# A change to a kernel

A Trainium2 kernel in raw Bass for eight cores. Each change is traced through the code before it is run; then its result is given, and at the end why.

## The inputs

From the reference program:

~~~python
D_MODEL = 1024
BATCH = 8
SEQ = 2048
DEPTH = 2
DEC_BATCH = 128
DEC_SEQ = 4
PAST_LEN = 16384
D_PLE = 256
EPS = 1e-6
A_GROUPS = 4
D_A = D_MODEL // 2
A_CH = D_A // A_GROUPS
CHUNK = 128
D_B = D_MODEL // 2
CONV_W = 3
C_GROUPS = 4
D_C = D_MODEL // 2
C_CH = D_C // C_GROUPS
POOL_WINDOWS = (2, 4, 8, 16)
MAX_WIN = 16
N_BRANCH = 3
SPLITS = (D_A, 2 * D_A, 2 * D_A + D_B, 2 * D_A + 2 * D_B, 2 * D_A + 3 * D_B, 2 * D_A + 3 * D_B + D_C)
D_IN_TOTAL = 2 * D_A + 3 * D_B + D_C + N_BRANCH * D_MODEL
D_FF = 2816
def setup_inputs(seed: int = 0) -> dict:
    key = jax.random.key(seed)
    ks = iter(jax.random.split(key, 48))
    def nrm(shape, scale):
        return jax.random.normal(next(ks), shape, jnp.float32) * scale
    def gain(shape):
        return 1.0 + nrm(shape, 0.05)
    L = DEPTH
    return {
        'x_prompt': nrm((BATCH, SEQ, D_MODEL), 1.0),
        'x_sample': nrm((DEC_BATCH, DEC_SEQ, D_MODEL), 1.0),
        'state_conv': nrm((L, DEC_BATCH, CONV_W - 1, D_B), 1.0),
        'state_pool': nrm((L, DEC_BATCH, MAX_WIN - 1, D_C), 1.0),
        'p_prompt': nrm((L, BATCH, SEQ, D_PLE), 1.0),
        'p_sample': nrm((L, DEC_BATCH, DEC_SEQ, D_PLE), 1.0),
        'g_ffn1': gain((L, D_MODEL)),
        'w_ffn1_up': nrm((L, D_MODEL, 2 * D_FF), D_MODEL ** -0.5),
        'w_ffn1_down': nrm((L, D_FF, D_MODEL), D_FF ** -0.5),
        'g_mix': gain((L, D_MODEL)),
        'w_in': nrm((L, D_MODEL, D_IN_TOTAL), D_MODEL ** -0.5),
        'a_ln_g': gain((L, D_A)),
        'a_ln_b': nrm((L, D_A), 0.02),
        'a_ws': nrm((L, A_GROUPS, CHUNK, CHUNK), 0.5 * CHUNK ** -0.5),
        'a_bs': 1.0 + nrm((L, A_GROUPS, CHUNK), 0.1),
        'a_out': nrm((L, D_A, D_MODEL), D_A ** -0.5),
        'b_conv': nrm((L, CONV_W, D_B), CONV_W ** -0.5),
        'b_out': nrm((L, D_B, D_MODEL), D_B ** -0.5),
        'c_w': nrm((L, C_GROUPS, C_CH, C_CH), C_CH ** -0.5),
        'c_scale': 1.0 + nrm((L, D_C), 0.1),
        'c_out': nrm((L, D_C, D_MODEL), D_C ** -0.5),
        'w_o': nrm((L, D_MODEL, D_MODEL), D_MODEL ** -0.5),
        'g_ffn2': gain((L, D_MODEL)),
        'w_ffn2_up': nrm((L, D_MODEL, 2 * D_FF), D_MODEL ** -0.5),
        'w_ffn2_down': nrm((L, D_FF, D_MODEL), D_FF ** -0.5),
        'g_ple': gain((L, D_MODEL)),
        'w_ple_gate': nrm((L, D_MODEL, D_MODEL), D_MODEL ** -0.5),
        'w_ple_proj': nrm((L, D_PLE, D_MODEL), D_PLE ** -0.5),
        'g_final': gain((D_MODEL,)),
    }
~~~

## The kernel

This version passes the check below. Parts that the changes do not touch are left out, as marked.

~~~python
import numpy as np
from contextlib import ExitStack
import concourse.bass as bass
import concourse.mybir as mybir
from concourse.bass_utils import run_bass_kernel_spmd
F32 = mybir.dt.float32
BF16 = mybir.dt.bfloat16
AF = mybir.ActivationFunctionType
ALU = mybir.AluOpType
L = 2
D = 1024
DFF = 2816
NF = DFF // 128
DIN = 6144
EPS = 1e-6
NSLOT = 4
SLOT_EL = 3072
NV = 48
TT = 1088
WARM_FFN, WARM_MIX, WARM_PLE, WARM_NSTAT, WARM_XLD = 50, 70, 60, 30, 15
HEAD = 2
STAT_LAG = 8
G_FFN1, G_MIX, G_FFN2, G_PLE, C_SCALE, B_CONV = 0, 8, 16, 24, 32, 36
MERGED = [16, 17, 18, 19, 20, 21, 0, 1]
GROUPS = [[(0, 512), (512, 512)], [(0, 384), (384, 384), (768, 320)]]
CGROUPS = [[(0, 512, "p"), (512, 512, "p")], [(0, 512, "p"), (512, 512, "p"), (1024, 64, "s")]]
NBLK = [8, 9]
def meeting(c0, n, groups):
    return [i for i, g in enumerate(groups) if g[0] < c0 + n and c0 < g[0] + g[1]]
def block(i):
    return i * 128, (64 if i == 8 else 128)
class Tally:
    def __init__(self):
        self.sems, self.value, self.after, self.make = {}, {}, {}, None
    def restart(self):
        self.value = {}
    def sem(self, name):
        if name not in self.sems:
            self.sems[name] = self.make(name)
        return self.sems[name]
    def tick(self, name, *key, by=1):
        self.value[name] = self.value.get(name, 0) + by
        self.after[name, key] = self.value[name]
        return self.sem(name), by
    def land(self, name, *key):
        return self.tick(name, *key, by=16)
    def done(self, name, *key):
        return self.sem(name), self.after.get((name, key), 1)
class Ring:
    def __init__(self):
        self.turn, self.held, self.at = 0, {}, {}
    def take(self, among, key, freed_by):
        i = among[self.turn % len(among)]
        self.turn += 1
        self.at[key] = (i, self.held.get(i))
        self.held[i] = freed_by
    def peek(self, among):
        i = among[self.turn % len(among)]
        return i, self.held.get(i)
class CountingWalk:
    def matmul(self, *a, **k):
        return self
    transpose = activation = tensor_tensor = tensor_scalar = scalar_tensor_tensor = matmul
    tensor_copy = memset = affine_select = dma_start = wait_ge = then_inc = matmul
class Waits:
    def __init__(self, e):
        self.e, self.seen = e, {}
    def wait_ge(self, sem, n):
        if self.seen.get(sem.num, 0) < n:
            self.seen[sem.num] = n
            self.e.wait_ge(sem, n)
def build_nc():
    nc = bass.Bass("TRN2", target_bir_lowering=False)
    def din(name, shape):
        return nc.dram_tensor(name, list(shape), F32, kind="ExternalInput").ap()
    def dout(name, shape):
        return nc.dram_tensor(name, list(shape), F32, kind="ExternalOutput").ap()
    xp = din("xp", [2048, D]); xs = din("xs", [64, D])
    sconv = din("sconv", [L, 32, 512]); spool = din("spool", [L, 240, 512])
# ... lines 80 to 94 left out
    T = Tally()
    tick, land, done = T.tick, T.land, T.done
    banks_ring, ringA, ringB, ringP = Ring(), Ring(), Ring(), Ring()
    bank_at, tmpA_at, tmpB_at, pooled_at = banks_ring.at, ringA.at, ringB.at, ringP.at
    slabs, slot_of, place_of = {}, {}, []
    def plan_slabs(t, l):
        def ffn(w):
            for f in range(NF):
                slabs["up", t, l, w, f] = [(w_up[w][l, :, f * 128:(f + 1) * 128], 8, 128),
                                           (w_up[w][l, :, DFF + f * 128:DFF + (f + 1) * 128], 8, 128)]
            for d in range(8):
                slabs["down", t, l, w, d] = [(w_dn[w][l, :, d * 128:(d + 1) * 128], NF, 128)]
        ffn(0)
        for s in range(2):
            slabs["u", t, l, s] = [(w_in[l, :, s * 256:(s + 1) * 256], 8, 256)]
        for s in range(2):
            slabs["v", t, l, s] = [(w_in[l, :, 512 + s * 256:512 + (s + 1) * 256], 8, 256)]
        for j in range(4):
            slabs["conv", t, l, j] = [(w_in[l, :, o + j * 128:o + (j + 1) * 128], 8, 128) for o in (1536, 2048, 1024)]
        for s in range(2):
            slabs["xc", t, l, s] = [(w_in[l, :, 2560 + s * 256:2560 + (s + 1) * 256], 8, 256)]
        for dp in range(4):
            slabs["out", t, l, dp] = [(o[l, :, dp * 256:(dp + 1) * 256], 4, 256) for o in (a_out, b_out, c_out)]
            for d in (2 * dp, 2 * dp + 1):
                slabs["gate", t, l, d] = [(w_in[l, :, 3072 + br * 1024 + d * 128:3072 + br * 1024 + (d + 1) * 128], 8, 128)
                                          for br in range(3)]
        for s in range(4):
            slabs["wo", t, l, s] = [(w_o[l, :, s * 256:(s + 1) * 256], 8, 256)]
        ffn(1)
        for hf in range(2):
            slabs["pp", t, l, hf] = [(w_pp[l, :, hf * 512:(hf + 1) * 512], 2, 512)]
            for s in (2 * hf, 2 * hf + 1):
                slabs["pg", t, l, s] = [(w_pg[l, :, s * 256:(s + 1) * 256], 8, 256)]
    for t in range(2):
        for l in range(L):
            plan_slabs(t, l)
    slab_order = list(slabs)
    steps = []
    stage_turn = [0]
    stage_hold = [("ws_cast",), ("bd_cast",)]
    def free_slab(key, event):
        if len(place_of) < len(slab_order):
            nxt = slab_order[len(place_of)]
            place_of.append(nxt)
            slot_of[nxt] = slot_of[key]
            steps.append(("load", nxt, event))
    def schedule():
        add = steps.append
        lag = []
        add(("setup",))
        for s in range(NSLOT):
            k = slab_order[s]
            place_of.append(k)
            slot_of[k] = s
            add(("load", k, None))
        for t in range(2):
            G, C = GROUPS[t], CGROUPS[t]
            ng = len(G)
            rot = list(range(8 - ng))
            def bank(key, freed_by, rot=rot):
                banks_ring.take(rot, key, freed_by)
            def warm(n, rot=rot):
                add(("warm", n) + banks_ring.peek(rot))
            def after_x(n, d, g, t=t):
                add(("sq", t, n, d, g))
                lag.append(("stat", t, n, d, g))
                if len(lag) > STAT_LAG:
                    add(lag.pop(0))
            def flush():
                while lag:
                    add(lag.pop(0))
            def norm(n, t=t, ng=ng):
                for g in range(ng):
                    if n == 0:
                        add(("sq0", t, g))
                        warm(WARM_NSTAT)
                        add(("stat0", t, g))
                    add(("rstd", t, n, g))
                    add(("apply", t, n, g))
            def ffn(l, w, t=t, ng=ng):
                n = 4 * l + 2 * w
                norm(n)
                warm(WARM_FFN)
                def up(f, g):
                    k = (t, l, w, f, g)
                    bank(("up_g",) + k, ("silu",) + k)
                    bank(("up_u",) + k, ("act",) + k)
                    ringA.take([0, 1], ("silu",) + k, ("act",) + k)
                    add(("up",) + k)
                for g in range(ng):
                    for f in range(HEAD):
                        up(f, g)
                for f in range(HEAD):
                    free_slab(("up", t, l, w, f), ("up_u", t, l, w, HEAD - 1, ng - 1))
                for f in range(HEAD, NF):
                    for g in range(ng):
                        up(f, g)
                    free_slab(("up", t, l, w, f), ("up_u", t, l, w, f, ng - 1))
                p_left = list(range(NBLK[t])) if w == 0 else []
                def pload():
                    i = p_left.pop(0)
                    bank(("ptr", t, l, i), ("pcopy", t, l, i))
                    add(("pload", t, l, i))
                for d in range(8):
                    for g in range(ng):
                        k = (t, l, w, d, g)
                        bank(("down",) + k, ("res",) + k)
                        add(("down",) + k)
                        after_x(n + 1, d, g)
                    free_slab(("down", t, l, w, d), ("down", t, l, w, d, ng - 1))
                    if p_left:
                        pload()
                while p_left:
                    pload()
                flush()
            def mixer(l, t=t, ng=ng):
                norm(4 * l + 1)
                warm(WARM_MIX)
                if t == 1:
                    for k in range(3):
                        bank(("sttr", l, k), ("stcopy", l, k))
                    add(("state", l, stage_hold[0], stage_hold[1]))
                    stage_hold[0], stage_hold[1] = ("sttr", l, 1), ("sttr", l, 2)
                for g in range(ng):
                    for j in range(4):
                        bank(("u", t, l, j, g), ("ugelu", t, l, j, g))
                        add(("u", t, l, j, g))
                for s in range(2):
                    free_slab(("u", t, l, s), ("u", t, l, 3, ng - 1))
                for i in range(NBLK[t]):
                    bank(("v", t, l, i), ("vgelu", t, l, i))
                    ringA.take([0, 1], ("vsq", t, l, i), ("vsq", t, l, i))
                    add(("v", t, l, i))
                for s in range(2):
                    free_slab(("v", t, l, s), ("v", t, l, NBLK[t] - 1))
                add(("vstats", t, l))
                v_left = list(range(NBLK[t]))
                for j in range(4):
                    add(("convh", t, l, j))
                    for c in range(len(C)):
                        k = (t, l, j, c)
                        bank(("cg",) + k, ("ccopy",) + k)
                        bank(("xb",) + k, ("cin",) + k)
                        bank(("bg",) + k, ("ybin",) + k)
                        ringA.take([0, 1], ("ccopy",) + k, ("cin",) + k)
                        ringB.take([0, 1], ("tap",) + k, ("ybin",) + k)
                        add(("conv",) + k)
                        if v_left:
                            add(("vn", t, l, v_left.pop(0)))
                    add(("convs", t, l, j))
                    free_slab(("conv", t, l, j), ("bg", t, l, j, len(C) - 1))
                while v_left:
                    add(("vn", t, l, v_left.pop(0)))
                pc_lag = []
                def pc():
                    k = pc_lag.pop(0)
                    bank(("pc",) + k, ("pcs",) + k)
                    add(("pc",) + k)
                for j in range(4):
                    add(("xch", t, l, j))
                    for c in range(len(C)):
                        k = (t, l, j, c)
                        bank(("xc",) + k, ("xccopy",) + k)
                        ringP.take([0, 1, 2, 3], ("pfin",) + k, ("pc",) + k)
                        add(("xc",) + k)
                        pc_lag.append(k)
                        if len(pc_lag) > 3:
                            pc()
                    add(("xcs", t, l, j))
                    if j % 2:
                        free_slab(("xc", t, l, j // 2), ("xc", t, l, j, len(C) - 1))
                while pc_lag:
                    pc()
                if t == 1:
                    for what in ("trc", "trp"):
                        bank((what, l, 0), (what + "_copy", l))
                        bank((what, l, 1), (what + "_copy", l))
                        add((what, l, stage_hold[1]))
                        stage_hold[1] = (what + "_out", l)
                for c in range(len(C)):
                    for j in range(4):
                        k = (t, l, j, c)
                        bank(("sg",) + k, ("sgb",) + k)
                        ringB.take([0, 1], ("sgb",) + k, ("sgmul",) + k)
                        add(("sgate",) + k)
                for dp in range(4):
                    for d in (2 * dp, 2 * dp + 1):
                        for g in range(ng):
                            ringB.take([0, 1], ("acc", t, l, d, g), ("mg", t, l, d, g, 2))
                            for br in range(3):
                                k = (t, l, d, g, br)
                                bank(("gate",) + k, ("gsig",) + k)
                                bank(("ybr",) + k, ("mgm",) + k)
                                ringA.take([0, 1], ("gsig",) + k, ("mg" if br else "mgm",) + k)
                                add(("merge",) + k)
                        free_slab(("gate", t, l, d), ("ybr", t, l, d, ng - 1, 2))
                    free_slab(("out", t, l, dp), ("ybr", t, l, 2 * dp + 1, ng - 1, 2))
                for d in range(8):
                    for g in range(ng):
                        bank(("wo", t, l, d, g), ("wores", t, l, d, g))
                        add(("wo", t, l, d, g))
                        after_x(4 * l + 2, d, g)
                    if d % 2:
                        free_slab(("wo", t, l, d // 2), ("wo", t, l, d, ng - 1))
                flush()
            def ple(l, t=t, ng=ng):
                norm(4 * l + 3)
                warm(WARM_PLE)
                for s in range(4):
                    for g in range(ng):
                        for d in (2 * s, 2 * s + 1):
                            k = (t, l, d, g)
                            bank(("pg",) + k, ("psig",) + k)
                            bank(("pp",) + k, ("pmul",) + k)
                            ringA.take([0, 1], ("psig",) + k, ("pmul",) + k)
                            ringB.take([0, 1], ("pmul",) + k, ("padd",) + k)
                            add(("ple",) + k)
                            after_x(4 * l + 4, d, g)
                    free_slab(("pg", t, l, s), ("pp", t, l, 2 * s + 1, ng - 1))
                    if s % 2:
                        free_slab(("pp", t, l, s // 2), ("pp", t, l, 2 * s + 1, ng - 1))
                flush()
            for i in range(NBLK[t]):
                si = stage_turn[0] % 2
                stage_turn[0] += 1
                warm(WARM_XLD)
                bank(("xtr", t, i, 0), ("xcpa", t, i))
                bank(("xtr", t, i, 1), ("xcpd", t, i))
                add(("xload", t, i, si, stage_hold[si]))
                stage_hold[si] = ("xtr", t, i, 1)
            for l in range(L):
                ffn(l, 0)
                mixer(l)
                ffn(l, 1)
                ple(l)
            norm(8)
            warm(WARM_FFN)
            for i in range(NBLK[t]):
                si = stage_turn[0] % 2
                stage_turn[0] += 1
                bank(("ytr", t, i, 0), ("ycpa", t, i))
                bank(("ytr", t, i, 1), ("ycpd", t, i))
                add(("ystore", t, i, si, stage_hold[si]))
                stage_hold[si] = (f"yout{si}", t, i)
    schedule()
    assert len(place_of) == len(slab_order)
    with ExitStack() as es:
        def sb(name, shape, dt=F32):
            return es.enter_context(nc.sbuf_tensor("sb_" + name, list(shape), dt))
        xT = sb("xT", [128, 8, TT])
        hT = sb("hT", [128, 8, TT], BF16)
        R = sb("R", [128, 22, TT], BF16)
        vbf = sb("vbf", [128, 9, 512], BF16)
        pT = sb("pT", [128, 2, TT], BF16)
        slots = [sb(f"slot{i}", [128, SLOT_EL], BF16) for i in range(NSLOT)]
        stage = [sb(f"stage{i}", [128, D]) for i in range(2)]
        pstage = [sb(f"pstage{i}", [128, 256]) for i in range(2)]
        tmpA = [sb(f"tmpA{i}", [128, 512]) for i in range(2)]
        tmpB = [sb(f"tmpB{i}", [128, 512]) for i in range(2)]
        msb = sb("ms", [128, 512])
        rstd = sb("rstd", [128, 512])
        cinp = sb("cinp", [128, 2 + 1024])
        cins = sb("cins", [128, 4, 96])
        xcb = sb("xcb", [128, 15 + 1024])
        xcs = sb("xcs", [128, 4, 304])
        lev = [sb(f"lev{i}", [128, 15 + 512]) for i in range(2)]
        pooled = [sb(f"pooled{i}", [128, 512], BF16) for i in range(4)]
        hist_c = sb("hist_c", [128, L, 4, 2])
        hist_p = sb("hist_p", [128, L, 4, 15])
        vs_f = sb("vs_f", [64, 512])
        vstat = sb("vstat", [128, 9, 8])
        vg_s = sb("vg_s", [64, 512])
        vtmp = sb("vtmp", [128, 512])
        ident = sb("ident", [128, 128]); mask = sb("mask", [128, 128])
        ones_bf = sb("ones_bf", [128, 128], BF16)
        scr = sb("scr", [128, 1]); epsb = sb("epsb", [128, 1])
        invcnt = sb("invcnt", [128, 4, 16])
        vec_sb = sb("vec_sb", [128, L * NV + 8])
        wsT_b = sb("wsT_b", [128, L * 4, 128], BF16)
        bd_b = sb("bd_b", [64, L * 4, 64], BF16)
        cw_b = sb("cw_b", [128, L, 4, 128], BF16)
        bias4 = sb("bias4", [128, L, 4 * 128]); biass = sb("biass", [128, L, 4 * 64])
        lng = sb("lng", [128, L, 512]); lnb = sb("lnb", [128, L, 512])
        banks = [es.enter_context(nc.psum_tensor(f"bank{i}", [128, 512], F32)) for i in range(8)]
        T.make = lambda name: es.enter_context(nc.semaphore("s_" + name))
        ones_f = tmpB[0][:, 0:128]
        wsT_f = stage[0][:, :].rearrange("p (g t) -> p g t", t=128)
        bd_f = stage[1][0:64, 0:512].rearrange("p (g t) -> p g t", t=64)
        def slab_views(key):
            out, off = [], 0
            for _, kc, c in slabs[key]:
                out.append(slots[slot_of[key]][:, off:off + kc * c].rearrange("p (k c) -> p k c", c=c))
                off += kc * c
            assert off <= SLOT_EL
            return out
        def slab_in(key):
            return done(f"slab{slot_of[key]}", key)
        def vcol(l, off, c):
            o = l * NV + off + c
            return vec_sb[:, o:o + 1]
        def gain_col(n, c):
            if n == 8:
                return vec_sb[:, L * NV + c:L * NV + c + 1]
            return vcol(n // 4, (G_FFN1, G_MIX, G_FFN2, G_PLE)[n % 4], c)
        def cols(t, g):
            c0, n = GROUPS[t][g]
            return c0, n, slice(c0, c0 + n)
        def stat_bank(g):
            return banks[7 - g]
        def xsrc(t, i):
            return (xs, 64) if i == 8 else (xp[t * 1024 + i * 128:t * 1024 + (i + 1) * 128, :], 128)
        def tensor_program(e):
            w = Waits(e)
            def take(*key):
                b, freed = bank_at[key]
                if freed:
                    w.wait_ge(*done(*freed))
                return banks[b]
            def chain(out, pairs):
                last = None
                for i, (lt, rh) in enumerate(pairs):
                    last = e.matmul(out, lt, rh, start=(i == 0), stop=(i == len(pairs) - 1))
                return last
            for st in steps:
                kind, k = st[0], st[1:]
                if kind == "warm":
                    n, b, freed = k
                    w.wait_ge(*done("consts"))
                    if freed:
                        w.wait_ge(*done(*freed))
                    for _ in range(n):
                        e.matmul(banks[b][:, 0:128], ones_bf[:], ones_bf[:], start=True, stop=True)
                elif kind == "xload":
                    t, i, si, _ = k
                    _, m = block(i)
                    w.wait_ge(*done("ident"))
                    w.wait_ge(*done(f"xin{si}", t, i))
                    for hh in range(2):
                        b = take("xtr", t, i, hh)
                        for c in range(4):
                            last = e.transpose(b[:, c * 128:c * 128 + m], stage[si][:m, (4 * hh + c) * 128:(4 * hh + c + 1) * 128], ident[:m, :m])
                        last.then_inc(*tick("xtr", t, i, hh))
                elif kind == "stat0":
                    t, g = k
                    c0, n, cs = cols(t, g)
                    w.wait_ge(*done("sq0", t, g))
                    chain(stat_bank(g)[:, :n], [(ones_bf[:], hT[:, c, cs]) for c in range(8)]).then_inc(*tick("stat", t, 0, g))
                elif kind == "stat":
                    t, nn, d, g = k
                    c0, n, cs = cols(t, g)
                    w.wait_ge(*done("sq", t, nn, d, g))
                    src = R if nn % 4 == 0 else hT
                    last = e.matmul(stat_bank(g)[:, :n], ones_bf[:], src[:, d, cs], start=(d == 0), stop=(d == 7))
                    if d == 7:
                        last.then_inc(*tick("stat", t, nn, g))
                elif kind == "up":
                    t, l, wh, f, g = k
                    c0, n, cs = cols(t, g)
                    wg, wu = slab_views(("up", t, l, wh, f))
                    w.wait_ge(*slab_in(("up", t, l, wh, f)))
                    w.wait_ge(*done("apply", t, 4 * l + 2 * wh, g))
                    b = take("up_g", *k)
                    chain(b[:, :n], [(wg[:, kk, :], hT[:, kk, cs]) for kk in range(8)]).then_inc(*tick("up_g", *k))
                    b = take("up_u", *k)
                    chain(b[:, :n], [(wu[:, kk, :], hT[:, kk, cs]) for kk in range(8)]).then_inc(*tick("up_u", *k))
                elif kind == "down":
                    t, l, wh, d, g = k
                    c0, n, cs = cols(t, g)
                    wd, = slab_views(("down", t, l, wh, d))
                    w.wait_ge(*slab_in(("down", t, l, wh, d)))
                    w.wait_ge(*done("act", t, l, wh, NF - 1, g))
                    b = take("down", *k)
                    chain(b[:, :n], [(wd[:, kk, :], R[:, kk, cs]) for kk in range(NF)]).then_inc(*tick("down", *k))
                elif kind == "pload":
                    t, l, i = k
                    _, m = block(i)
                    w.wait_ge(*done(f"pin{i % 2}", t, l, i))
                    b = take("ptr", *k)
                    for kk in range(2):
                        last = e.transpose(b[:, kk * 128:kk * 128 + m], pstage[i % 2][:m, kk * 128:(kk + 1) * 128], ident[:m, :m])
                    last.then_inc(*tick("ptr", *k))
                elif kind == "state":
                    l = k[0]
                    w.wait_ge(*done("state", l, 2))
                    for q, (si, c_lo, m) in enumerate(((0, 0, 32), (0, 512, 120), (1, 0, 120))):
                        b = take("sttr", l, q)
                        for j in range(4):
                            last = e.transpose(b[:, j * 128:j * 128 + m], stage[si][:m, c_lo + j * 128:c_lo + (j + 1) * 128], ident[:m, :m])
                        last.then_inc(*tick("sttr", l, q))
                elif kind == "u":
                    t, l, j, g = k
                    c0, n, cs = cols(t, g)
                    wu, = slab_views(("u", t, l, j // 2))
                    w.wait_ge(*slab_in(("u", t, l, j // 2)))
                    w.wait_ge(*done("apply", t, 4 * l + 1, g))
                    b = take("u", *k)
                    o = (j % 2) * 128
                    chain(b[:, :n], [(wu[:, kk, o:o + 128], hT[:, kk, cs]) for kk in range(8)]).then_inc(*tick("u", *k))
                elif kind == "v":
                    t, l, i = k
                    t0, m = block(i)
                    b = take("v", *k)
                    for g in meeting(t0, m, GROUPS[t]):
                        w.wait_ge(*done("apply", t, 4 * l + 1, g))
                    for s in range(2):
# ... lines 500 to 520 left out
                elif kind == "pc":
# ... lines 522 to 525 left out
                    b = take("pc", *k)
                    e.matmul(b[:, :n], cw_b[:, l, j, :], pooled[pooled_at["pfin", t, l, j, c][0]][:, :n], start=True, stop=True).then_inc(*tick("pc", *k))
                elif kind in ("trc", "trp"):
                    l = k[0]
# ... lines 530 to 541 left out
                elif kind == "sgate":
# ... lines 543 to 546 left out
                    if c < 2:
                        for i in range(n // 128):
                            tb = c0 // 128 + i
                            w.wait_ge(*done("vn3", t, l, tb))
                            last = e.matmul(b[:, i * 128:(i + 1) * 128], vbf[:, tb, j * 128:(j + 1) * 128], wsT_b[:, l * 4 + j, :], start=True, stop=True)
                    else:
                        w.wait_ge(*done("vn3", t, l, 8))
                        last = e.matmul(b[:, :64], vbf[:64, 8, j * 128:(j + 1) * 128], bd_b[:, l * 4 + j, :], start=True, stop=True)
                    last.then_inc(*tick("sg", *k))
                elif kind == "merge":
# ... lines 557 to 603 left out
        def scalar_program(e):
            w = Waits(e)
            for st in steps:
                kind, k = st[0], st[1:]
                if kind == "xload":
                    t, i = k[:2]
                    t0, m = block(i)
                    w.wait_ge(*done("xtr", t, i, 0))
                    src = banks[bank_at["xtr", t, i, 0][0]][:, :].rearrange("p (c t) -> p c t", t=128)[:, :, :m]
                    e.activation(out=xT[:, 0:4, t0:t0 + m], in_=src, func=AF.Copy).then_inc(*tick("xcpa", t, i))
                elif kind == "sq0":
# ... lines 615 to 633 left out
                elif kind == "rstd":
                    t, nn, g = k
                    c0, n, cs = cols(t, g)
                    if g == 0 and nn:
                        w.wait_ge(*done("consts"))
                        e.activation(out=scr[:, 0:1], in_=epsb[:, 0:1], func=AF.Ln)
                    w.wait_ge(*done("consts"))
                    w.wait_ge(*done("stat", t, nn, g))
                    if g:
# ... lines 643 to 651 left out
                elif kind == "up":
# ... lines 653 to 656 left out
                    if freed:
                        w.wait_ge(*done(*freed))
                    e.activation(out=tmpA[ti][:, :n], in_=banks[bank_at[("up_g",) + k][0]][:, :n], func=AF.Silu).then_inc(*tick("silu", *k))
                elif kind == "pload":
                    t, l, i = k
                    t0, m = block(i)
                    w.wait_ge(*done("ptr", *k))
                    src = banks[bank_at[("ptr",) + k][0]][:, 0:256].rearrange("p (k c) -> p k c", c=128)[:, :, :m]
                    e.activation(out=pT[:, :, t0:t0 + m], in_=src, func=AF.Copy).then_inc(*tick("pcopy", *k))
                elif kind == "state":
                    l = k[0]
                    for q, (m, dst) in enumerate(((32, cins[:, :, 0:32]), (120, xcs[:, :, 0:120]), (120, xcs[:, :, 120:240]))):
                        w.wait_ge(*done("sttr", l, q))
                        src = banks[bank_at["sttr", l, q][0]][:, :].rearrange("p (j c) -> p j c", c=128)[:, :, :m]
                        e.activation(out=dst, in_=src, func=AF.Copy).then_inc(*tick("stcopy", l, q))
                elif kind == "u":
                    t, l, j, g = k
                    c0, n, cs = cols(t, g)
                    w.wait_ge(*done("u", *k))
                    e.activation(out=R[:, j, cs], in_=banks[bank_at[("u",) + k][0]][:, :n], func=AF.Gelu_apprx_tanh).then_inc(*tick("ugelu", *k))
                elif kind == "v":
                    t, l, i = k
                    t0, m = block(i)
                    dst = vg_s[:m, :] if i == 8 else vbf[:m, i, :]
                    w.wait_ge(*done("v", *k))
                    e.activation(out=dst, in_=banks[bank_at[("v",) + k][0]][:m, :], func=AF.Gelu_apprx_tanh,
                                 accum_out=vstat[:m, i, 0:1]).then_inc(*tick("vgelu", *k))
                    w.wait_ge(*done("vgelu", *k))
# ... lines 685 to 704 left out
                elif kind == "conv":
# ... lines 706 to 709 left out
                    if freed:
                        w.wait_ge(*done(*freed))
                    e.activation(out=tmpA[ti][:, :n], in_=banks[bank_at[("cg",) + k][0]][:, :n], func=AF.Copy).then_inc(*tick("ccopy", *k))
                elif kind == "xc":
                    t, l, j, c = k
                    c0, n, what = CGROUPS[t][c]
                    w.wait_ge(*done("xc", *k))
                    src = banks[bank_at[("xc",) + k][0]]
                    if what == "p":
                        if j or l or t:
# ... lines 720 to 724 left out
                elif kind == "pc":
# ... lines 726 to 728 left out
                    w.wait_ge(*done("const", "vec"))
                    e.activation(out=R[:, 12 + j, c0:c0 + n], in_=banks[bank_at[("pc",) + k][0]][:, :n], func=AF.Copy,
                                 scale=vcol(l, C_SCALE, j)).then_inc(*tick("pcs", *k))
                elif kind in ("trc", "trp"):
# ... lines 733 to 735 left out
                    m0, m1 = (2, 32) if kind == "trc" else (15, 64)
                    e.activation(out=stage[1][0:m0, 0:512], in_=banks[bank_at[kind, l, 0][0]][0:m0, :], func=AF.Copy)
                    e.activation(out=stage[1][0:m1, 512:1024], in_=banks[bank_at[kind, l, 1][0]][0:m1, :], func=AF.Copy).then_inc(*tick(kind + "_copy", l))
                elif kind == "merge":
                    t, l, d, g, br = k
# ... lines 741 to 743 left out
                    if freed:
                        w.wait_ge(*done(*freed))
                    e.activation(out=tmpA[ti][:, :n], in_=banks[bank_at[("gate",) + k][0]][:, :n], func=AF.Sigmoid).then_inc(*tick("gsig", *k))
                elif kind == "ple":
                    n = cols(k[0], k[3])[1]
                    w.wait_ge(*done("pg", *k))
                    ti, freed = tmpA_at[("psig",) + k]
                    if freed:
                        w.wait_ge(*done(*freed))
                    e.activation(out=tmpA[ti][:, :n], in_=banks[bank_at[("pg",) + k][0]][:, :n], func=AF.Sigmoid).then_inc(*tick("psig", *k))
                elif kind == "ystore":
                    t, i, si, freed = k
                    _, m = block(i)
                    w.wait_ge(*done("ytr", t, i, 0))
                    w.wait_ge(*done(*freed))
                    e.activation(out=stage[si][:m, 0:512], in_=banks[bank_at["ytr", t, i, 0][0]][:m, :], func=AF.Copy).then_inc(*tick("ycpa", t, i))
        def vector_program(e):
            w = Waits(e)
            taps_before = pool_before = None
            def tmpB_for(*key):
                i, freed = tmpB_at[key]
                if freed:
                    w.wait_ge(*done(*freed))
                return tmpB[i]
            for st in steps:
                kind, k = st[0], st[1:]
                if kind == "setup":
# ... lines 771 to 777 left out
                    e.tensor_copy(out=bd_b[:], in_=bd_f).then_inc(*tick("bd_cast"))
                elif kind == "xload":
                    t, i = k[:2]
                    t0, m = block(i)
                    w.wait_ge(*done("xtr", t, i, 1))
                    src = banks[bank_at["xtr", t, i, 1][0]][:, :].rearrange("p (c t) -> p c t", t=128)[:, :, :m]
                    e.tensor_copy(out=xT[:, 4:8, t0:t0 + m], in_=src).then_inc(*tick("xcpd", t, i))
                elif kind == "apply":
# ... lines 786 to 792 left out
                elif kind == "up":
# ... lines 794 to 796 left out
                    w.wait_ge(*done("up_u", *k))
                    e.tensor_tensor(out=R[:, f, cs], in0=tmpA[tmpA_at[("silu",) + k][0]][:, :n], in1=banks[bank_at[("up_u",) + k][0]][:, :n],
                                    op=ALU.mult).then_inc(*tick("act", *k))
                elif kind == "down":
                    t, l, wh, d, g = k
                    c0, n, cs = cols(t, g)
                    w.wait_ge(*done("down", *k))
                    e.scalar_tensor_tensor(out=xT[:, d, cs], in0=banks[bank_at[("down",) + k][0]][:, :n], scalar=0.5, in1=xT[:, d, cs],
                                           op0=ALU.mult, op1=ALU.add).then_inc(*tick("res", *k))
                elif kind == "vstats":
                    t, l = k
                    w.wait_ge(*done("consts"))
                    w.wait_ge(*done("vsq", t, l, NBLK[t] - 1))
                    e.tensor_scalar(out=vstat[:, :, 2], in0=vstat[:, :, 0], scalar1=1.0 / 512.0, scalar2=None, op0=ALU.mult).then_inc(*tick("vmean", *k))
# ... lines 811 to 828 left out
                elif kind == "conv":
# ... lines 830 to 840 left out
                    w.wait_ge(*done("xb", *k))
                    e.tensor_tensor(out=buf[:, o:o + n], in0=tmpA[tmpA_at[("ccopy",) + k][0]][:, :n], in1=banks[bank_at[("xb",) + k][0]][:, :n],
                                    op=ALU.mult).then_inc(*tick("cin", *k))
                    w.wait_ge(*done("cin", *k))
# ... lines 845 to 853 left out
                    w.wait_ge(*done("bg", *k))
                    e.tensor_tensor(out=R[:, 8 + j, c0:c0 + n], in0=tb[:, :n], in1=banks[bank_at[("bg",) + k][0]][:, :n], op=ALU.mult).then_inc(*tick("ybin", *k))
                elif kind == "convs":
                    t, l, j = k
                    w.wait_ge(*done("consts"))
                    w.wait_ge(*done("cin", t, l, j, 1))
                    e.tensor_copy(out=hist_c[:, l, j, :], in_=cinp[:, 1024:1026]).then_inc(*tick("convs", *k))
# ... lines 861 to 870 left out
                elif kind == "xc":
# ... lines 872 to 896 left out
                    if t == 0 and c == 0:
                        tb = lev[(j + 1) % 2]
                        e.scalar_tensor_tensor(out=pooled[pi][:, 16:n], in0=cur[:, o + 16:o + n], scalar=1.0 / win, in1=xin[:, o + 16:o + n],
                                               op0=ALU.mult, op1=ALU.subtract)
                        w.wait_ge(*done("consts"))
                        e.tensor_tensor(out=tb[:, 0:16], in0=cur[:, o:o + 16], in1=invcnt[:, j, :], op=ALU.mult).then_inc(*tick("pfix", *k))
                        w.wait_ge(*done("pfix", *k))
# ... lines 904 to 911 left out
                elif kind == "sgate":
                    t, l, j, c = k
                    c0, n, _ = CGROUPS[t][c]
                    tb = tmpB_for("sgb", *k)
                    b = banks[bank_at[("sg",) + k][0]]
                    w.wait_ge(*done("sg", *k))
                    w.wait_ge(*done("const", "all"))
# ... lines 919 to 928 left out
                elif kind == "merge":
# ... lines 930 to 932 left out
                    ta = tmpA[tmpA_at[("gsig",) + k][0]]
                    y = banks[bank_at[("ybr",) + k][0]]
                    w.wait_ge(*done("gsig", *k))
                    w.wait_ge(*done("ybr", *k))
# ... lines 937 to 945 left out
                elif kind == "wo":
                    t, l, d, g = k
                    c0, n, cs = cols(t, g)
                    w.wait_ge(*done("wo", *k))
                    e.tensor_tensor(out=xT[:, d, cs], in0=xT[:, d, cs], in1=banks[bank_at[("wo",) + k][0]][:, :n], op=ALU.add).then_inc(*tick("wores", *k))
                elif kind == "ple":
                    t, l, d, g = k
# ... lines 953 to 955 left out
                    w.wait_ge(*done("pp", *k))
                    e.tensor_tensor(out=tb[:, :n], in0=tmpA[tmpA_at[("psig",) + k][0]][:, :n], in1=banks[bank_at[("pp",) + k][0]][:, :n],
                                    op=ALU.mult).then_inc(*tick("pmul", *k))
                    w.wait_ge(*done("pmul", *k))
                    e.tensor_tensor(out=xT[:, d, cs], in0=xT[:, d, cs], in1=tb[:, :n], op=ALU.add).then_inc(*tick("padd", *k))
                elif kind == "ystore":
# ... lines 962 to 964 left out
                    w.wait_ge(*done(*freed))
                    e.tensor_copy(out=stage[si][:m, 512:1024], in_=banks[bank_at["ytr", t, i, 1][0]][:m, :]).then_inc(*tick("ycpd", t, i))
        def gpsimd_program(e):
            w = Waits(e)
            for st in steps:
                kind, k = st[0], st[1:]
                if kind == "setup":
# ... lines 972 to 975 left out
                    e.affine_select(out=mask[:], in_=ones_f, pattern=[[1, 128]], compare_op=ALU.is_ge, fill=0.0, base=0,
                                    channel_multiplier=-1).then_inc(*tick("mask"))
                    e.memset(ones_bf[:], 1.0 / 1024.0)
                    e.memset(epsb[:], EPS)
                    for j in range(4):
# ... lines 981 to 984 left out
                    e.memset(vstat[:], 1.0)
                    e.memset(hist_c[:], 0.0).then_inc(*tick("consts"))
                    e.dma_start(out=cw_b[:], in_=c_w.rearrange("l g c d -> c l g d")).then_inc(*land("cw"))
                elif kind == "load":
# ... lines 989 to 1008 left out
        def sync_program(e):
            w = Waits(e)
            for st in steps:
                kind, k = st[0], st[1:]
                if kind == "setup":
# ... lines 1014 to 1021 left out
                    T.after["const", ("vec",)] = T.after["const", ("all",)]
                elif kind == "xload":
                    t, i, si, freed = k
                    src, m = xsrc(t, i)
# ... lines 1026 to 1119 left out
_NC_CACHE = {}
# ... lines 1121 to 1138 left out
~~~

## The check

Each version is built for the chip and then run in the instruction-level simulator with its race detector on. The run must end, and the outputs must be finite and agree with the reference within bounds. A version can fail by a data race, a semaphore race, a deadlock, NaN or inf, wrong values, a read of memory that it has not written, or a refusal by the build. The simulator fills memory that was never written with NaN and refuses most reads of bytes that still belong to an earlier tile.

## Change 1, to the kernel above

~~~diff
--- before.py
+++ after.py
@@ -17,7 +17,6 @@
 SLOT_EL = 3072
 NV = 48
 TT = 1088
-WARM_FFN, WARM_MIX, WARM_PLE, WARM_NSTAT, WARM_XLD = 50, 70, 60, 30, 15
 HEAD = 2
 STAT_LAG = 8
 G_FFN1, G_MIX, G_FFN2, G_PLE, C_SCALE, B_CONV = 0, 8, 16, 24, 32, 36
@@ -153,8 +152,6 @@
             rot = list(range(8 - ng))
             def bank(key, freed_by, rot=rot):
                 banks_ring.take(rot, key, freed_by)
-            def warm(n, rot=rot):
-                add(("warm", n) + banks_ring.peek(rot))
             def after_x(n, d, g, t=t):
                 add(("sq", t, n, d, g))
                 lag.append(("stat", t, n, d, g))
@@ -167,14 +164,12 @@
                 for g in range(ng):
                     if n == 0:
                         add(("sq0", t, g))
-                        warm(WARM_NSTAT)
                         add(("stat0", t, g))
                     add(("rstd", t, n, g))
                     add(("apply", t, n, g))
             def ffn(l, w, t=t, ng=ng):
                 n = 4 * l + 2 * w
                 norm(n)
-                warm(WARM_FFN)
                 def up(f, g):
                     k = (t, l, w, f, g)
                     bank(("up_g",) + k, ("silu",) + k)
@@ -209,7 +204,6 @@
                 flush()
             def mixer(l, t=t, ng=ng):
                 norm(4 * l + 1)
-                warm(WARM_MIX)
                 if t == 1:
                     for k in range(3):
                         bank(("sttr", l, k), ("stcopy", l, k))
@@ -299,7 +293,6 @@
                 flush()
             def ple(l, t=t, ng=ng):
                 norm(4 * l + 3)
-                warm(WARM_PLE)
                 for s in range(4):
                     for g in range(ng):
                         for d in (2 * s, 2 * s + 1):
@@ -317,7 +310,6 @@
             for i in range(NBLK[t]):
                 si = stage_turn[0] % 2
                 stage_turn[0] += 1
-                warm(WARM_XLD)
                 bank(("xtr", t, i, 0), ("xcpa", t, i))
                 bank(("xtr", t, i, 1), ("xcpd", t, i))
                 add(("xload", t, i, si, stage_hold[si]))
@@ -328,7 +320,6 @@
                 ffn(l, 1)
                 ple(l)
             norm(8)
-            warm(WARM_FFN)
             for i in range(NBLK[t]):
                 si = stage_turn[0] % 2
                 stage_turn[0] += 1
@@ -417,14 +408,7 @@
                 return last
             for st in steps:
                 kind, k = st[0], st[1:]
-                if kind == "warm":
-                    n, b, freed = k
-                    w.wait_ge(*done("consts"))
-                    if freed:
-                        w.wait_ge(*done(*freed))
-                    for _ in range(n):
-                        e.matmul(banks[b][:, 0:128], ones_bf[:], ones_bf[:], start=True, stop=True)
-                elif kind == "xload":
+                if kind == "xload":
                     t, i, si, _ = k
                     _, m = block(i)
                     w.wait_ge(*done("ident"))
@@ -437,6 +421,7 @@
                 elif kind == "stat0":
                     t, g = k
                     c0, n, cs = cols(t, g)
+                    w.wait_ge(*done("consts"))
                     w.wait_ge(*done("sq0", t, g))
                     chain(stat_bank(g)[:, :n], [(ones_bf[:], hT[:, c, cs]) for c in range(8)]).then_inc(*tick("stat", t, 0, g))
                 elif kind == "stat":
~~~

### Trace

1. The hunks in order.
- Constants: the line `WARM_FFN, WARM_MIX, WARM_PLE, WARM_NSTAT, WARM_XLD` goes.
- `schedule`: the helper `warm`, which appended `("warm", n) + banks_ring.peek(rot)`, goes.
- `norm`: `warm(WARM_NSTAT)` between `sq0` and `stat0` goes.
- `ffn`, `mixer`, `ple`: one `warm` each after `norm` goes.
- Block load loop: `warm(WARM_XLD)` before the two `xtr` takes goes.
- After `norm(8)`: `warm(WARM_FFN)` goes.
- `tensor_program`: the `warm` branch goes, with a wait on `consts`, a wait on the peeked bank's `freed`, and n matmuls into `banks[b][:, 0:128]`. `xload` becomes the first `if`.
- `stat0`: gains `w.wait_ge(*done("consts"))`.

2. Does ring assignment or any semaphore count move? `peek` returns `i, self.held.get(i)` and leaves `turn` and `held` alone. So turn 0 still gives bank 0 to `("xtr",0,0,0)`, turn 1 gives bank 1, and turn 6 wraps to bank 0 with freed_by `("xcpa",0,0)`. The warm matmuls carried no `then_inc`, so `T.value` and `T.after` are the same for every name. `steps` merely loses tuples. Slab order and `free_slab` do not use them. No target of any wait changes.

3. Does a removed name remain in use? `schedule` is printed in full, and all the calls in it are in the diff: NSTAT, FFN twice, MIX, PLE, XLD. No other printed line uses a `WARM_` constant or `warm`. The printed branches of the other engines do not test for kind `warm`.

4. First `consts` wait on the tensor queue. Previously it came ahead of the first transpose. Who needs `ones_bf` there? The GpSimd program does `e.memset(ones_bf[:], 1.0 / 1024.0)`, later `e.memset(hist_c[:], 0.0).then_inc(*tick("consts"))`. Tensor reads of `ones_bf` are now only in `stat0` and `stat`. The first in list order is `stat0` for t=0, g=0, since `ffn(0,0)` calls `norm(0)` before any `after_x`. The added wait there is on the same key `()` with the same value as every other `consts` wait. Later `stat` steps come after it on the same tensor queue, so they start past the wait. Closed by the added line in `stat0`.

5. Does the first transpose need `consts` for `ident`? The `xload` branch keeps `w.wait_ge(*done("ident"))` and the `xin{si}` wait, so t=0, i=0 is held on both before `e.transpose(..., ident[:m, :m])`. The `ident` build is in left-out GpSimd lines and is not guessed at. The wait itself named for it stands in printed code. The `ones_f` scratch, an alias of `tmpB[0]`, is not a tensor operand, so the tensor queue's earlier wait did not guard it for a tensor read.

6. The removed bank waits. Each `warm` waited on the holder of the next bank. Does the next real user wait for the same event? `take` does `b, freed = bank_at[key]` and `if freed: w.wait_ge(*done(*freed))`.
- Before `xload`: the next taker is `xtr ... 0`, same bank as the peek.
- After `norm` in `ffn`: `up_g` calls `take("up_g", *k)`.
- In `mixer`: at t=0 `take("u", *k)`, at t=1 `take("sttr", l, q)`.
- In `ple`, and for `ytr`, the tensor branches are left out; the schedule still records a freed event for them through `bank(...)`.
- NSTAT: the peeked bank at t=0 is the one that `up_g` takes next.
`Waits.seen` only skips a wait already satisfied to that value on this queue, so removing an earlier wait makes the later one issue for itself. Each wait shown moves later, to its real use.

7. The stat banks are not taken through the ring, so they might have leaned on a warm wait. `stat_bank(g)` is `banks[7 - g]`: banks 7, 6 at t=0, and 7, 6, 5 at t=1. At t=0 `rot` is 0 to 5, so bank 5 is an ordinary bank there, and at t=1 it becomes the stat bank for g=2. Can `stat0` (1,2) write bank 5 before a t=0 reader (such as `ycpa` or `ycpd`) has finished?
- The t=1 load makes 18 takes over banks 0 to 4. Take 17 reuses the bank of take 12, freed by `("xcpd",1,5)`; take 18 reuses that of take 13, freed by `("xcpa",1,6)`.
- Thus before `stat0` the tensor queue has waited for a VectorE copy and a ScalarE copy of t=1. Both come after every t=0 `ystore` copy on their engines. The Trainium skill's PSUM page says that the ScalarE and VectorE queues are strict FIFO.
- The peeked wait, `("xcpd",1,6)` (take 14), added only a slightly later event of the same sort. It never named bank 5, because `peek` was over `rot` = 0 to 4.
Bank 5 is therefore ordered through the retained `take` waits.

8. Banks 7 and 6 between norms. For `stat` of norm n+1 with d=0, `start=True` overwrites a bank that ScalarE's `rstd` of norm n reads. In `ffn`, `up` waits `done("apply", t, 4*l+2*wh, g)`; in `mixer`, `u` waits `done("apply", t, 4*l+1, g)`. Those come before the `down` or `wo` steps whose `after_x` feeds `stat`. For `ple`, `stat` itself waits on `sq` of the new norm, computed from the updated x, which needs the gated products of the applied norm. A warm wait named a rotating bank's earlier reader, not the `rstd` read, so nothing is lost there.

9. Did the warm matmuls write bytes that a later read counted on? They filled columns 0 to 127 of a bank with a mean of ones. The next user overwrites. `xtr` with m=64 (i=8) writes `c * 128` to `c * 128 + 64`, and ScalarE reads `[:, :, :m]`, exactly those columns. `sttr` with m=32 or 120 is likewise read with `:m`. `up_g` writes `[:, :n]`, read as `[:, :n]`. `v` is read `[:m, :]`, across columns that the warm could not have covered anyway. No printed read depends on them.

10. Accumulation bits. The Trainium skill's PSUM page says that the first matmul of a group clears the bits of its bank and quadrants. Did the warm's `start=True` supply a clear that later groups need? `chain` uses `start=(i == 0)`, `stat` uses `start=(d == 0)`, and `pc` and `sgate` use `start=True`. The stat bank was never a warm target. Each printed accumulating group clears for itself.

11. New wait and deadlock. `consts` is raised in the GpSimd `setup`, the first step, ahead of the loads in list order, and previously the tensor queue waited on it before its very first transpose. Waiting later cannot close a cycle that the earlier wait did not. The first `rstd` on ScalarE also waits `consts` on its own line.

12. Weighing. No fault appears in the printed lines. The riskiest access is the read of `ones_bf` in the first `stat0`, closed by its new `consts` wait; next is the bank 5 rewrite at t=1, closed by the `take` waits on `xcpd` and `xcpa` of t=1. The removed work had no readers and no increments. The forecast is a pass.

Verdict before the run: it passes the check (chance of passing: 96 in 100).

### Result

The version passed the check. It also gave the right result on a Trainium2 chip.

## Why change 1 passed

A near version failed with a data race:

~~~text
RaceCondition: Single-core race (core 0)
READ(sb_ones_bf) without proper synchronization with prior op WRITE(sb_ones_bf) which is Pool instruction #8, but this READ is only synchronized with Pool instructions through #7.
Prior Instruction I-30315 :  PL Memset out=[dt.bfloat16@sb_ones_bf_set:[[128, 128], [1, 128]]] mode=Const constant=14976 
Current Instruction I-130 :  PE Matmult out=[dt.float32@bank7_set:[[512, 128], [1, 512]]] in=[dt.bfloat16@sb_hT_set:[[8704, 128], [1, 512]], dt.bfloat16@sb_ones_bf_set:[[128, 128], [1, 128]]] start_tensor_calc=True stop_tensor_calc=False tile_size=(128, 128) tile_position=(0, 0) 
~~~

From that version to this one:

~~~diff
--- before.py
+++ after.py
@@ -422,4 +422,5 @@
                     t, g = k
                     c0, n, cs = cols(t, g)
+                    w.wait_ge(*done("consts"))
                     w.wait_ge(*done("sq0", t, g))
                     chain(stat_bank(g)[:, :n], [(ones_bf[:], hT[:, c, cs]) for c in range(8)]).then_inc(*tick("stat", t, 0, g))
~~~

The easiest place to break was the order between the Pool write `e.memset(ones_bf[:], 1.0 / 1024.0)` and its first TensorE read. Before the change, the deleted `warm` branch waited on `consts` ahead of the first transpose, and that wait also covered every later use of `ones_bf`. With the branch gone, the remaining waits before `stat0` did not cover it. The added `w.wait_ge(*done("consts"))` does: `consts` is raised on the later `e.memset(hist_c[:], 0.0)`, and later `stat` steps follow on the same tensor queue.

The near version differs by that line alone. Its message names the write as Pool instruction #8 (I-30315) and the read as I-130, into bank7 with start true and stop false. That is `stat_bank(0)` at c=0 of the chain in `stat0`. Constant 14976 is the bf16 pattern of 1/1024. The read was ordered only through #7, likely the mask `affine_select` printed just before; the path that carried this order is not printed.

The rule is the message's: a read must be synchronized with the prior write on another engine. The removed bank waits did no other work, because `peek` changes no ring state and each `take` shown keeps its own wait.

The trace in hindsight. The forecast was right. Step 4 decided it, by asking who needs `ones_bf` once `warm` is gone and closing on the added wait. Two remarks in step 9 are false, though its conclusion stands. `ones_bf` holds 1/1024, so each warm output was 128/1024² = 1/8192, not a mean of ones. The read of `v` spans all 512 columns of its bank, and these include columns 0 to 127, which a warm in that bank did cover. The recount in step 7 holds: nine blocks make 18 takes over five banks, so take 17 waits on `("xcpd",1,5)`, take 18 on `("xcpa",1,6)`, and the lost peek was `("xcpd",1,6)`. Steps 5 and 6 left the `ident` build and the `ple` and `ytr` tensor branches open as left out; the pass settles these for the check, and the chip run gave the right result.

To carry over. When removing dummy work from an engine's stream, list the waits that it carried, and check that the first remaining read of each constant on that engine still follows, by its own waits or through another engine's, an increment on the write itself or, where the write is a compute instruction, on a later compute instruction or drain of the engine that wrote it.
